# A change to a kernel

A Trainium2 kernel in raw Bass. Each change is traced through the code before it is run; then its result is given, and at the end why.

## The inputs

From the reference program:

~~~python
D_MODEL = 1024
BATCH = 1
SEQ = 256
DEPTH = 2
CTX_LEN = 256
GRID_W = 64
HEAD_DIM = 64
N_GROUPS = 4
GROUP_W = D_MODEL // N_GROUPS
MIX_W = N_GROUPS * GROUP_W
HEADS_PER_GROUP = GROUP_W // HEAD_DIM
CHUNK = 128
DIFF_D = HEAD_DIM // 2
NA_ROWS = 8
NA_COLS = 16
NA_QCOLS = 16
NA_KCOLS = 32
N_EXPERTS = 16
EXPERT_FF = D_MODEL
CAPACITY_FACTOR = 2
ROPE_BASE = 10000.0
EPS = 1e-6
DIFF_Q_BLOCK = 128
A_END = 2 * GROUP_W
B_END = A_END + GROUP_W
C_END = B_END + 3 * GROUP_W
IN_W = C_END + 3 * GROUP_W
N_MIXERS = 2
N_LRU_LAYERS = (DEPTH + 1) // 2
N_POOL_LAYERS = DEPTH // 2
D_FF = 11 * D_MODEL // 4
D_RNN = 5 * D_MODEL // 4
LRU_HEADS = 16
LRU_HEAD_DIM = D_RNN // LRU_HEADS
CONV_WIDTH = 4
LRU_C = 8.0
POOL_WINDOWS = (2, 4, 8, 16)
POOL_GROUPS = len(POOL_WINDOWS)
POOL_GROUP_DIM = D_MODEL // POOL_GROUPS
PLE_DIM = 256
RMS_EPS = 1e-6
_drawn_inputs = setup_inputs
def setup_inputs(seed=0):
    out = dict(first_inputs(seed))
    for name, value in second_inputs(seed + 1).items():
        if name != "x":
            out[name + "_2"] = value
    return out
def setup_inputs(seed=0):
    import zlib
    import numpy as np
    out = dict(_drawn_inputs(seed))
    spreads = {}
    factors = {'norm1_g': 5.895,
     'norm2_g': 5.801,
     'head_out_g': 4.436,
     'sgu_b': 199.858,
     'diff_qn_g': 8.0,
     'diff_kn_g': 8.0,
     'diff_lambda': 3.467,
     'na_qn_g': 8.0,
     'na_kn_g': 8.0,
     'na_rpb': 8.0,
     'lru_conv_b_2': 167.872,
     'lru_b_a_2': 200.0,
     'lru_b_x_2': 200.0,
     'pool_b_2': 56.217,
     'ple_norm_2': 194.432,
     'ffn1_norm_2': 8.0,
     'mix_norm_2': 5.462,
     'lru_w_a_2': 41.592,
     'lru_w_x_2': 23.392,
     'lru_a_param_2': 37.936,
     'pool_scale_2': 6.268,
     'ffn2_norm_2': 8.0,
     'lru_w_in_2': 8.0,
     'lru_conv_w_2': 8.0,
     'lru_w_out_2': 8.0,
     'ple_w_gate_2': 2.841}
    for name, (base, spread) in spreads.items():
        noise = np.random.default_rng([zlib.crc32(name.encode()), seed]).standard_normal(out[name].shape)
        drawn = base * np.exp(spread * noise) if base else spread * noise
        out[name] = jnp.asarray(drawn.astype(out[name].dtype))
    for name, factor in factors.items():
        out[name] = (out[name] * factor).astype(out[name].dtype)
    return out
~~~

## The kernel

This version passes the check below. Parts that the changes do not touch are left out, as marked.

~~~python
from contextlib import ExitStack
import math
import numpy as np
import concourse.bass as bass
from concourse import mybir
F32 = mybir.dt.float32
F32R = mybir.dt.float32r
BF16 = mybir.dt.bfloat16
ALU = mybir.AluOpType
ACT = mybir.ActivationFunctionType
AX = mybir.AxisListType.X
P = 128
# ... lines 13 to 15 left out
LAYERS = 2
POOL_NORM, LAST_NORM = 2 * LAYERS + 4 + 1, 2 * LAYERS + 4 * LAYERS
EPS = 1e-6
HEADS, HEAD = 4, 64
GROUP = HEADS * HEAD
DIFF = HEAD // 2
# ... lines 22 to 24 left out
CAP = 2 * N // EXPERTS
# ... lines 26 to 47 left out
CONST = {"ident": P, "slot_row": CAP, "slot_col": 1, "band_c": P // DIFF, "band_d": P // HEAD, "cos": 4 * DIFF, "sin": 4 * DIFF}
CONST_W = sum(CONST.values())
ATT = {"cs_d": 2 * P, "cos_n": 2 * N, "sin_n": 2 * N, "no_bias": N}
ATT_W = sum(ATT.values())
def columns(parts, name):
    at = 0
    for key, width in parts.items():
        if key == name:
            return slice(at, at + width)
        at += width
    raise KeyError(name)
# ... lines 59 to 68 left out
COUNTS = {
# ... lines 70 to 72 left out
    "qk_turned": 8, "qk_t_act": 4, "qk_t_dve": 4, "sgu_mixed": 1, "sgu_done": 1,
    "fourier_uv": 4, "uv_ready": 4, "fourier_done": 4, "fourier_read": 2,
    "c_bands": 16, "d_bands": 16, "c_scores": 32, "c_max": 32, "c_exp": 32, "c_weights": 16, "c_turned": 16, "c_wt": 16, "c_pv": 16, "c_out": 4,
    "d_scores": 16, "d_max": 16, "d_exp": 16, "d_turned": 16, "d_wt": 16, "d_pv": 16, "d_out": 16,
# ... lines 77 to 85 left out
def before(name, layer):
    return COUNTS[name] * layer
# ... lines 88 to 100 left out
def build(nc, dram, out_t):
    ctx = ExitStack()
    with ctx:
        def sb(name, shape, dt=F32):
            return ctx.enter_context(nc.sbuf_tensor(name, shape, dt))
        sems = {}
        def sem(name):
            if name not in sems:
                sems[name] = ctx.enter_context(nc.semaphore(name))
            return sems[name]
        def large(stack, suffix, dt):
            return [stack.enter_context(nc.sbuf_tensor(name + suffix, shape, dt)) for name, shape in (
# ... lines 113 to 117 left out
        const = sb("const", [P, CONST_W])
# ... lines 119 to 143 left out
        q_band = part(7168, 8192).rearrange("p (b f) -> p b f", b=8)
# ... lines 145 to 148 left out
        qk_t = part(13312, 15360).rearrange("p (b f) -> p b f", b=4)
# ... lines 150 to 161 left out
        def biases(q, h):
            at = rel_bias[:, q, h, :]
            none = 2048 + columns(ATT, "no_bias").start
            return bass.AP(at.tensor, at.offset, [list(at.ap[0]), [none - N * (HEADS * q + h), 2], [1, N]])
        y_sq = att[:, columns(ATT, "cos_n").start:columns(ATT, "sin_n").stop]
# ... lines 167 to 208 left out
        ident = const[:, columns(CONST, "ident")]
        slot_row = const[:, columns(CONST, "slot_row")]
        slot_col = const[:, columns(CONST, "slot_col")]
# ... lines 212 to 217 left out
        Y_PIECES = [(GROUP * i, HEADS, 4 * HEADS * i) for i in range(4)]
# ... lines 219 to 241 left out
        scaled_before = [sum(KT * s for j, (_, s) in enumerate(norms[:i]) if not in_halves(j) and not by_token(j))
# ... lines 243 to 284 left out
        parts_of = [2 if n >= chunk_at["ffn", 0] and f else 1 for n, f in enumerate(halved)]
# ... lines 286 to 297 left out
        for n, floats in enumerate(halved):
# ... lines 299 to 326 left out
        def halve_lead(act, n, j=None):
            for i in range(parts_of[n]) if j is None else (j,):
# ... lines 329 to 331 left out
                act.activation(halves(n)[0][:, at], slot(n)[:, at], ACT.Copy).then_inc(sem("chunk_lead"), 1)
# ... lines 333 to 338 left out
        def units(l):
            return [(q, h) for q in (range(4) if l == 0 else range(2)) for h in range(HEADS)]
        def keys(q):
            return (0, 512) if q < 2 else (256, 256)
        block = ctx.enter_context(nc.Block())
        @block.sync
        def _(sp):
            loaded = sem("setup_loaded")
# ... lines 347 to 349 left out
            sp.dma_start(const[:, :], dram["const"]).then_inc(loaded, 16)
# ... lines 351 to 389 left out
            def load_homes():
                sp.wait_ge(sem("d_pv"), len(units(1)) + before("d_pv", 1))
                for n, i in home_of.items():
# ... lines 393 to 396 left out
                    for j, piece_ in enumerate(HOME_PIECES[i]):
# ... lines 398 to 419 left out
                        load(a + i, "ada_w", SLOT)
                    later_tables()
                else:
                    load(n, "w_in", SLOT)
                for i in range(1, 3):
                    load(n + i, "w_in", SLOT)
                head_tables(l)
                load(n + 3, "w_in", KT * GROUP)
                load(n + 3, "w_in", KT * GROUP, lo=KT * GROUP, first=False)
                load(n + 4, "w_in", KT * GROUP)
                if l == 0:
                    for step in range(1, 5):
                        ada(step)
                for i in range(2):
                    load(chunk_at["w_out", l] + i, "w_out", SLOT)
                if l == 0:
                    for step in range(5, 6):
                        ada(step)
                for e in range(EXPERTS):
                    for c in range(6):
                        if l and e == 0 and c == 3:
                            load_homes()
                        name = ("exp_gate", "exp_up", "exp_down")[c // 2]
                        if expert_chunk(l, e) + c in home_of:
                            read_to[name] += P * SLOT
                        else:
                            load(expert_chunk(l, e) + c, name, SLOT)
                    if l and e == EARLY_PLE:
                        load(chunk_at["ple_proj", 0], "ple_w", 2 * D + 2 * N)
            for l in range(LAYERS):
                ffn(2 * l)
                if l == 0:
                    n = chunk_at["lru", 0]
                    for first, branch in ((n, D_RNN), (n + 5, 0)):
                        for i in range(0, RT, 4):
                            load(first + i // 4, "lru_w", D * min(4, RT - i))
                        if branch:
                            load(n + 3, "lru_w", P * len(PAIRS))
                            load(n + 4, "lru_w", P * len(PAIRS))
                    for i in range(KT // 2):
                        load(n + 8 + i, "lru_w", 2 * RT * P)
                else:
                    load(chunk_at["pool", 0], "pool_w", KT * GROUP + len(POOLS) * WINDOW)
                ffn(2 * l + 1)
                n = chunk_at["ple", l]
                if l:
                    load(chunk_at["ple_proj", l], "ple_w", 2 * D + 2 * N)
                load(n, "ple_w", SLOT)
                load(n + 1, "ple_w", SLOT)
            for lo in (0, KT // 2):
                hi = lo + KT // 2
                sp.wait_ge(sem("norm_scaled"), NORM_END - KT + hi)
# ... lines 472 to 504 stand in the diff
            return part(0, 4096).rearrange("p (k t) -> p k t", k=KT) if i < 4 else \
                part(2560, 4608).rearrange("p (k t) -> p k t", k=KT)
        def norm_pe(pe, release, i):
            width = 2 * N if i == 0 else N
            for lo in range(0, 2 * N, width):
                for k in range(KT):
                    pe.wait_ge(sem("norm_squares"), KT * i + k + 1)
                    mm = pe.matmul(ps[:, 7 if lo else 0, lo:lo + width], mean_w, squares(i)[:, k, lo:lo + width], start=k == 0, stop=k == KT - 1)
                    if k == 0:
                        release(mm)
                mm.then_inc(sem("latent_mean_and_std" if i and lo == 0 else "norm_mean"), 1)
        def norm_mean(pe, release, i):
            pe.wait_ge(sem("square_added"), (KT - 2) * (i - 2 * LAYERS + 1))
            pe.wait_ge(sem("norm_squares"), KT * i + KT)
            out = ps[:, mean_bank(i), 0:N]
            release(pe.matmul(out, mean_w, sq_sum, start=True, stop=False))
            pe.matmul(out, mean_w, squares(i)[:, KT - 1, :], start=False, stop=True).then_inc(sem("norm_mean"), 1)
        def mean_bank(i):
            return 4 if i in (2 * LAYERS + 3, 2 * LAYERS + 7, LAST_NORM) else 0
        def norm_squares(act, i, added):
            width = norms[i][0]
            name, start, tiles = added
            for k in range(KT):
                if k % tiles == 0:
                    act.wait_ge(sem(name), start + k // tiles + 1)
                act.activation(squares(i)[:, k, 0:width], x_res[:, k, 0:width], ACT.Square).then_inc(sem("norm_squares"), 1)
        def norm_act(act, i, rs):
            width = norms[i][0]
            act.wait_ge(sem("norm_mean"), i + 1)
            act.activation(rs[:, 0:width], ps[:, mean_bank(i), 0:width], ACT.Sqrt, bias=eps_col[:, 0:1]).then_inc(sem("norm_std"), 1)
        def norm_act_by_stream(act, i, rs, stream):
            act.wait_ge(*((sem("latent_mean_and_std"), 1) if stream == 0 else (sem("norm_mean"), i + 1)))
            at = slice(N * stream, N * stream + N)
            act.activation(rs[:, at], ps[:, 7 * stream, at], ACT.Sqrt, bias=eps_col[:, 0:1])\
                .then_inc(sem("norm_std" if stream else "latent_mean_and_std"), 1)
        def square(act, i, d):
            act.activation(squares(i)[:, d, :], x_res[:, d, 0:N], ACT.Square).then_inc(sem("norm_squares"), 1)
        def lead(act, d, gain):
            act.activation(h_lead[:, d, :], x_res[:, d, 0:N], ACT.Copy, scale=gain(d)).then_inc(sem("norm_led"), 1)
        def rest(dve, i, d, gain):
            dve.wait_ge(sem("norm_led"), KT * sum(in_halves(j) for j in range(i)) + d + 1)
            dve.scalar_tensor_tensor(h_rest[:, d, :], x_res[:, d, 0:N], gain(d), h_lead[:, d, :],
                                     ALU.mult, ALU.subtract).then_inc(sem("norm_halved"), 1)
        def add_square(dve, i, d, order=range(KT)):
            if d in (0, KT - 1):
                return
            dve.wait_ge(sem("norm_squares"), KT * i + d + 1)
            sums = squares(i)[:, order[0], :] if d == 1 else sq_sum
            dve.tensor_tensor(sq_sum, sums, squares(i)[:, order[d], :], ALU.add).then_inc(sem("square_added"), 1)
            dve.wait_ge(sem("square_added"), (KT - 2) * (i - 2 * LAYERS) + d)
        def norm_gain(name, l):
            g = vec2[:, columns(VEC2, name)]
            return lambda k: g[:, KT * l + k:KT * l + k + 1]
        def head_gain(l):
            return vec1[:, l, columns(VEC1, "head_out_g")]
# ... lines 560 to 570 left out
        def first_lead(act, s, half):
            for k in range(KT // 2 * half, KT // 2 * half + KT // 2):
                act.wait_ge(sem("norm_scaled"), first_order(s, k) + 1)
                act.activation(in_lead[:, k, N * s:N * s + N], in_exact[:, k, N * s:N * s + N], ACT.Copy)\
# ... lines 575 to 597 left out
        def norm_in_dve(dve, link, i, rs, gain, shift):
# ... lines 599 to 606 left out
            for j, (s, k) in enumerate(todo):
# ... lines 608 to 626 left out
        def tokens_of(l, j):
            s, which, a = j // 4, j // 2 % 2, j % 2
            return (which + s) % 2, 2 * s + a, (4, 5, 6, 1, 2, 3, 1, 2)[j]
# ... lines 630 to 649 left out
        @block.tensor
        def _(pe):
# ... lines 652 to 662 left out
            def stay_busy(bank, times):
                one = zeros[:, :]
                four = bass.AP(one.tensor, one.offset, [list(one.ap[0]), [0, 4], list(one.ap[1])])
                for _ in range(times):
# ... lines 667 to 720 left out
            def projection(l):
# ... lines 722 to 728 left out
                def job_product(j, k):
                    c, t, lo, width, _ = jobs[j]
# ... lines 731 to 781 left out
            def fourier_channels(l):
                pe.wait_ge(sem("cs_loaded"), 16 + before("cs_loaded", l))
                tiles = 4 if l == 0 else 2
                pe.wait_ge(sem("qk_t_act"), 2 + before("qk_t_act", l))
                pe.wait_ge(sem("qk_t_dve"), 2 + before("qk_t_dve", l))
                cs = att[:, columns(ATT, "cs_d")]
# ... lines 788 to 792 left out
            def fourier_tokens(l):
# ... lines 794 to 796 left out
                cos_n = att[:, columns(ATT, "cos_n")].rearrange("p (a n) -> p a n", a=2)
                sin_n = att[:, columns(ATT, "sin_n")].rearrange("p (a n) -> p a n", a=2)
                for s in range(2 if l == 0 else 1):
                    if s == 0:
                        pe.wait_ge(sem("sgu_done"), 1 + before("sgu_done", l))
                    for nt in range(2):
                        pe.wait_ge(sem("uv_ready"), 2 * s + 2 + before("uv_ready", l))
                        step = 0
                        for a in range(2):
                            for w, table in enumerate((cos_n, sin_n)):
# ... lines 807 to 819 left out
            def turn_qk(l, which):
                src = (qk_c, qk_d)[which]
                if which == 0:
                    for engine in ("act", "dve"):
                        pe.wait_ge(sem(f"proj_read_{engine}"), sum(j[4] == engine for j in proj_jobs(l)) + before(f"proj_read_{engine}", l))
                pe.wait_ge(sem("qk_ready"), which + 1 + before("qk_ready", l))
                for b in range(4):
# ... lines 827 to 830 left out
                    mm.then_inc(sem("qk_turned"), 1)
            def attention_c(l):
                todo = units(l)
                pe.wait_ge(sem("qk_t_act"), 2 + before("qk_t_act", l))
                pe.wait_ge(sem("qk_t_dve"), 2 + before("qk_t_dve", l))
                def scores(u):
# ... lines 837 to 842 left out
                    pe.wait_ge(sem("c_bands"), u + 1 + before("c_bands", l))
                    for m in range(2):
                        pe.matmul(ps[:, 2 * (u % 3) + m, 0:width], q_band[:, 2 * (u % 4) + m, :],
                                  qk_t[:, 2 + (2 * h + m) // 4, lo:lo + width], start=True, stop=True)\
                            .then_inc(sem("c_scores"), 1)
# ... lines 848 to 851 left out
                for u, (q, h) in enumerate(todo):
# ... lines 853 to 872 left out
            def attention_d(l):
                todo = units(l)
                pe.wait_ge(sem("qk_t_act"), 4 + before("qk_t_act", l))
                pe.wait_ge(sem("qk_t_dve"), 4 + before("qk_t_dve", l))
                def scores(u):
# ... lines 878 to 882 left out
                    pe.wait_ge(sem("d_bands"), u + 1 + before("d_bands", l))
                    pe.matmul(ps[:, u % 3, 0:width], q_band[:, u % 8, :], qk_t[:, 2 + h // 2, lo:lo + width],
                              start=True, stop=True).then_inc(sem("d_scores"), 1)
# ... lines 886 to 895 left out
                for u, (q, h) in enumerate(todo):
# ... lines 897 to 915 left out
            def merge(l):
# ... lines 917 to 920 left out
                for k in range(KT):
# ... lines 922 to 925 left out
                    if k == 4:
                        pe.wait_ge(sem("d_out"), len(units(l)) + before("d_out", l))
# ... lines 928 to 1100 left out
            def experts(l):
# ... lines 1102 to 1104 left out
                for e in range(EXPERTS):
# ... lines 1106 to 1111 left out
                    for which in range(2):
                        for k in range(KT):
                            c = n + 2 * which + k // 4
                            if k % 4 * parts_of[c] % 4 == 0:
                                loaded(pe, c, k % 4 // 2)
                            if k == 0 and which == 0 and e:
                                pe.wait_ge(sem("exp_silu"), e + before("exp_silu", l))
                            if k == 0 and which == 1 and e:
                                pe.wait_ge(sem("exp_hid"), e + before("exp_hid", l))
                            for half in range(2):
                                at = D * (k % 4) + 512 * half
                                mm = expert_product(ps[half * m:half * m + m, which, :], xe[:, k, :], c, at,
# ... lines 1124 to 1126 left out
                        if e == 0 and which < streams:
                            spread_group(l, which)
# ... lines 1129 to 1244 left out
            def lru(norm):
# ... lines 1246 to 1273 left out
                for o in range(RT):
                    mine = [i for i, (a, _) in enumerate(PAIRS) if a == o]
# ... lines 1276 to 1278 left out
                    for which in range(2):
                        for i in mine:
                            mm = pe.matmul(ps[:, 3 + o % 4, N * which:N * which + N],
                                           slot(n + 3 + which)[:, P * i:P * i + P],
# ... lines 1283 to 1374 left out
            pe.wait_ge(sem("setup_loaded"), 16 * 4)
            for l in range(LAYERS):
# ... lines 1377 to 1396 left out
                pe.wait_ge(sem("c_exp"), 2 * len(units(l)) + before("c_exp", l))
# ... lines 1398 to 1416 left out
            for j, d in enumerate(PLE_ORDER):
# ... lines 1418 to 1422 left out
        @block.scalar
        def _(act):
# ... lines 1425 to 1429 left out
            def ada_group(step):
                act.wait_ge(weights_used, chunk_at["ada", step] + 4)
                act.activation(ada_rows, ps[:, 7, :], ACT.Copy).then_inc(sem("ada_rows"), 1)
            def first_ada(half):
                act.wait_ge(weights_used, chunk_at["ada", 0] + 2 * half + 2)
                own = slice(256 * half, 256 * half + 256)
                act.activation(ada_rows[:, own], ps[:, 7, own], ACT.Copy).then_inc(sem("ada_rows"), 1)
            def projection(l, chunks, tiles=range(4)):
                for j, (c, t, lo, width, engine) in enumerate(proj_jobs(l)):
                    if engine != "act" or c not in chunks or t not in tiles:
                        continue
                    act.wait_ge(sem("proj_done"), j + 1 + before("proj_done", l))
                    if c == 2:
                        ins = act.activation(gated[:, t, :], ps[:, j % 6, :], ACT.Gelu_apprx_tanh)
                    elif c < 2:
                        ins = act.activation((qk_c, qk_d)[c][:, t, lo:lo + width], ps[:, j % 6, 0:width], ACT.Copy)
                    else:
                        tokens = 2 * N if l == 0 else N
                        ins = act.activation(fourier_in[:, t, 0:tokens], ps[:, j % 6, 0:tokens], ACT.Copy)
                    ins.then_inc(sem("proj_read_act"), 1)
            def mix_std(lo, hi, width):
                act.activation(mix_ss[:, lo:hi], mix_ss[:, lo:hi], ACT.Sqrt, bias=eps_col[:, 0:1], scale=1.0 / width)\
                    .then_inc(sem("mix_std"), 1)
            def qk_stats(l):
                act.wait_ge(sem("proj_read_act"), 8 + before("proj_read_act", l))
                act.activation(sq_c, qk_c.rearrange("p t f -> p (t f)"), ACT.Square).then_inc(sem("mix_squares"), 1)
                act.wait_ge(sem("mix_sums"), 1 + before("mix_sums", l))
                act.activation(sq_d, qk_d.rearrange("p t f -> p (t f)"), ACT.Square).then_inc(sem("mix_squares"), 1)
                act.wait_ge(sem("mix_sums"), 2 + before("mix_sums", l))
                mix_std(0, 64, DIFF)
                mix_std(64, 96, HEAD)
                halve_lead(act, chunk_at["w_in", l] + 4)
                act.wait_ge(sem("c_normed"), 1 + before("c_normed", l))
                src = qk_c.rearrange("p t f -> p (t f)").rearrange("p (g w e) -> p g w e", w=2, e=8)
                dst = swapped.rearrange("p (g w e) -> p g w e", w=2, e=8)
                for w in range(2):
                    act.activation(dst[:, :, w, :], src[:, :, 1 - w, :], ACT.Copy).then_inc(sem("c_swapped"), 1)
            def gate_stats(l):
                tiles = 4 if l == 0 else 2
                act.wait_ge(sem("proj_read_act"), 8 + tiles + before("proj_read_act", l))
                act.wait_ge(sem("qk_ready"), 1 + before("qk_ready", l))
                act.activation(sq_v[:, 0:GROUP * tiles].rearrange("p (t f) -> p t f", t=tiles),
                               gated[:, 0:tiles, GROUP:2 * GROUP], ACT.Square).then_inc(sem("mix_squares"), 1)
                act.wait_ge(sem("mix_sums"), 3 + before("mix_sums", l))
                mix_std(96, 96 + 4 * tiles, HEAD)
            def read_fourier_uv(l):
                for t in range(4 if l == 0 else 2):
                    act.wait_ge(sem("fourier_uv"), t + 1 + before("fourier_uv", l))
                    if t == 0:
                        act.wait_ge(sem("sgu_done"), 1 + before("sgu_done", l))
                    act.activation(uv_flat[:, t, :], ps[:, t, :], ACT.Copy).then_inc(sem("uv_ready"), 1)
            uv_flat = part(4096, 6144).rearrange("p (t f) -> p t f", t=4)
            def read_qk_t(l, which):
                for b in (0, 2):
# ... lines 1484 to 1489 stand in the diff
                    width = keys(todo[u][0])[1]
                    if u >= 3:
                        act.wait_ge(sem("c_turned"), u - 2 + before("c_turned", l))
                    for m in range(2):
                        i = 2 * u + m
                        act.wait_ge(sem("c_max"), i + 1 + before("c_max", l))
                        act.activation(expo[:, 2 * (u % 3) + m, 0:width], ps[:, 2 * (u % 3) + m, 0:width], ACT.Exp,
                                       bias=c_max[:, i:i + 1], accum_out=c_den[:, i:i + 1]).then_inc(sem("c_exp"), 1)
                act.wait_ge(sem("qk_turned"), 4 + before("qk_turned", l))
                for u in range(3):
                    softmax(u)
                for u, (q, h) in enumerate(todo):
                    width = keys(q)[1]
                    act.wait_ge(sem("c_turned"), u + 1 + before("c_turned", l))
                    if u >= 2:
# ... lines 1505 to 1510 stand in the diff
                todo = units(l)
                def softmax(u):
                    width = keys(todo[u][0])[1]
                    act.wait_ge(sem("d_max"), u + 1 + before("d_max", l))
                    if todo[u][0] < 2:
                        act.activation(expo[:, u % 4, :], expo[:, u % 4, :], ACT.Exp, bias=d_max[:, u:u + 1], scale=-1.0,
                                       accum_out=d_den[:, u:u + 1]).then_inc(sem("d_exp"), 1)
                        return
                    if u >= 4:
                        act.wait_ge(sem("d_turned"), u - 3 + before("d_turned", l))
                    act.activation(expo[:, u % 4, 0:width], ps[:, u % 3, 0:width], ACT.Exp, bias=d_max[:, u:u + 1],
                                   accum_out=d_den[:, u:u + 1]).then_inc(sem("d_exp"), 1)
                softmax(0)
                for u in range(len(todo)):
                    if l == 0 and u in (5, 12):
                        ada_group(3 if u == 5 else 4)
                    if l == 0 and u in (2, 4, 6):
                        y_std(l, u // 2 - 1)
                    if u in (0, 2, 4):
                        y_squares(l, u // 2)
                    if l == 0 and u == len(todo) // 2:
                        halve_lead(act, chunk_at["w_out", l])
                    if u + 1 < len(todo):
                        softmax(u + 1)
                    width = keys(todo[u][0])[1]
                    act.wait_ge(sem("d_turned"), u + 1 + before("d_turned", l))
                    if u >= 2:
# ... lines 1538 to 1543 stand in the diff
                if piece:
                    act.wait_ge(sem("y_sums"), piece + before("y_sums", l))
                if piece == 0:
                    act.wait_ge(sem("sgu_done"), 1 + before("sgu_done", l))
                    act.wait_ge(sem("fourier_read"), tiles // 2 + before("fourier_read", l))
                elif piece == 2:
                    act.wait_ge(sem("c_out"), tiles + before("c_out", l))
                elif piece == 3:
                    act.wait_ge(sem("d_out"), len(units(l)) + before("d_out", l))
                act.activation(y_sq[:, 0:tiles * heads * HEAD].rearrange("p (t f) -> p t f", t=tiles),
                               ycat[:, 0:tiles, lo:lo + heads * HEAD], ACT.Square).then_inc(sem("y_squares"), 1)
            def y_std(l, piece):
                tiles = 4 if l == 0 else 2
                _, heads, at = Y_PIECES[piece]
                act.wait_ge(sem("y_sums"), piece + 1 + before("y_sums", l))
                ss = y_ss[:, at:at + heads * tiles]
                act.activation(ss, ss, ACT.Sqrt, bias=eps_col[:, 0:1], scale=1.0 / HEAD).then_inc(sem("y_std"), 1)
            def lead_of_y(l, tiles_):
                for k in tiles_:
                    act.wait_ge(sem("y_turned"), k + 1 + before("y_turned", l))
                    width = 2 * N if l == 0 else N
                    act.activation(out_lead[:, k, 0:width], ps[:, Y_BANKS[k], 0:width], ACT.Copy,
                                   scale=head_gain(l)[:, k:k + 1]).then_inc(sem("y_t"), 1)
            def route(l):
                tiles = 4 if l == 0 else 2
                act.wait_ge(sem("norm_mean"), 2 * l + 2)
                act.activation(tok_rstd[:, 0:tiles], ps[:, 7, 64:64 + tiles], ACT.Sqrt, bias=eps_col[:, 0:1])\
                    .then_inc(sem("norm_std"), 1)
                act.activation(exp_table, eps_col[:, 0:1], ACT.Exp)
                act.wait_ge(sem("logits_shifted"), 1 + before("logits_shifted", l))
                act.activation(logit[:, 0:EXPERTS * tiles], logit[:, 0:EXPERTS * tiles], ACT.Exp).then_inc(sem("logits_exp"), 1)
                act.wait_ge(sem("tok_rstd"), 1 + before("tok_rstd", l))
                for j in range(2 * tiles):
                    half, t, bank = tokens_of(l, j)
                    act.wait_ge(sem("h_turned"), j + 1 + before("h_turned", l))
                    act.activation(h_tok(l)[:, t, 512 * half:512 * half + 512], ps[:, bank, :], ACT.Copy, scale=tok_rstd[:, t:t + 1])\
                        .then_inc(sem("h_tok_lead"), 1)
                    if j == 5:
                        ada_group(5)
                pick(l, 0)
            def pick(l, half):
                banks = 8 if l == 0 else 4
                for b in range(0, banks, 2):
                    act.wait_ge(sem("gathered"), banks * half + b + 1 + before("gathered", l))
                    out, own = picked_bank(l, b)
                    for k in range(2):
                        col = mod[:, l, 3 * KT + 2 * (b % 4) + k, b // 4:b // 4 + 1]
                        ins = act.activation(out[:, k, :, :], own[:, k, :, :], ACT.Identity, bias=col)
                    ins.then_inc(sem("picked_act"), 1)
            def experts(l):
                m = 2 * CAP if l == 0 else CAP
                streams = m // CAP
                act.wait_ge(sem("spread_rows"), streams + before("spread_rows", l))
                for e in range(EXPERTS):
# ... lines 1598 to 1603 left out
                    if e == 0:
                        for s in range(streams):
                            act.wait_ge(sem("spread"), s + 1 + before("spread", l))
                            act.activation(aff_bc, ps[:, 4:8, 0:N], ACT.Copy).then_inc(sem("aff_copied"), 1)
# ... lines 1608 to 1611 left out
                    act.activation(hid_exp_t[:, 0:8 * m].rearrange("p (b m) -> p b m", b=4), turned, ACT.Copy)\
# ... lines 1613 to 1615 left out
                    for s in range(streams):
                        ins = act.activation((o_lat, o_ctx)[s][32 * j:32 * j + 32, 0:512], ps[32 * s:32 * s + 32, 3, :], ACT.Copy)
                    ins.then_inc(sem("o_read"), 1)
            def ffn_evict(i, c):
# ... lines 1620 to 1623 left out
                act.activation(gates, ps[:, bank:bank + 2, N:2 * N], ACT.Copy).then_inc(sem("ffn_products_rest"), 1)
# ... lines 1625 to 1627 left out
                act.activation(hidden, ps[:, up:up + 2, N:2 * N], ACT.Copy).then_inc(sem("ffn_products_rest"), 1)
# ... lines 1629 to 1631 left out
                act.activation(hid[:, 2 * c:2 * c + 2, 0:N], hidden, ACT.Copy).then_inc(sem("ffn_led"), 1)
# ... lines 1633 to 1636 left out
            def down_rest(i, d):
                if not narrow(i, d):
                    act.wait_ge(sem("ffn_summed"), KT * i + d + 1)
                    act.activation(down_f[:, d % 2, :], ps[:, d, N:2 * N], ACT.Copy).then_inc(sem("ffn_down_rest"), 1)
# ... lines 1641 to 1664 left out
            def lru():
                v = lambda name: vec2[:, columns(VEC2, name)]
# ... lines 1667 to 1681 left out
                for o in range(RT):
                    act.activation(l_a[:, o, :], l_r[:, o, :], ACT.Exp, scale=lru_s[5][:, o:o + 1]).then_inc(sem("lru_a"), 1)
                for o in range(RT):
                    act.activation(l_r[:, o, :], l_r[:, o, :], ACT.Tanh, scale=lru_s[4][:, o:o + 1])\
# ... lines 1686 to 1695 left out
                for o in range(RT):
                    act.wait_ge(sem("lru_out"), o + 1)
                    act.activation(y_lead[:, o, :], l_gate[:, o, :], ACT.Copy).then_inc(sem("lru_led"), 1)
# ... lines 1699 to 1706 left out
            def pool_gains():
                n, gain = chunk_at["pool", 0], norm_gain("mix_norm", 1)
                loaded(act, n)
                for k in range(KT):
                    w = slot(n)[:, GROUP * k:GROUP * k + GROUP]
                    act.activation(w, w, ACT.Copy, scale=gain(k)).then_inc(sem("pool_gained"), 1)
# ... lines 1713 to 1717 left out
            def pooling():
# ... lines 1719 to 1722 left out
                for g in (0, 2):
                    act.wait_ge(sem("pool_mapped"), g + 1)
                    for t in range(2):
                        ins = act.activation(pool_z[:, t, N * g:N * g + N], ps[:, 4 + g, N * t:N * t + N], ACT.Copy,
                                             scale=tok_rstd[:, t:t + 1])
# ... lines 1728 to 1734 left out
            def ple_copies(l):
                for p in range(4):
                    act.wait_ge(sem("ple_proj"), 4 * l + p + 1)
                    act.activation(proj_of(l)[:, 2 * p:2 * p + 2, :], ps[:, 4 + p, :].rearrange("p (d t) -> p d t", d=2), ACT.Copy)\
# ... lines 1739 to 1775 left out
                    act.wait_ge(sem("ple_added"), len(PLE_TILES) * (l + 1))
                    lead(act, 7, gain)
                squares_of(4)
                if following:
                    halve_lead(act, following[1])
            act.wait_ge(sem("setup_loaded"), 16 * 4)
            act.wait_ge(sem("cond_ready"), 1)
            act.activation(cond[:, :, 0:2], cond_in[:, :, :], ACT.Silu).then_inc(sem("cond_ready"), 1)
            act.wait_ge(sem("setup_made"), SETUP["memsets"])
            for l in range(LAYERS):
                if l:
                    act.activation(exp_table, eps_col[:, 0:1], ACT.Sqrt)
                norm_squares(act, 2 * l, ("moe_added", LAST_GROUP + before("moe_added", l - 1), 1) if l else ("setup_loaded", 16 * 4 - 1, KT))
                n, shift = chunk_at["w_in", l], mod[:, l, 0:KT, :]
                if l == 0:
                    act.activation(exp_table, eps_col[:, 0:1], ACT.Sqrt)
                    halve_lead(act, n, 0)
                    norm_act(act, 0, rstd)
                    first_ada(0)
                    first_lead(act, 0, 0)
                    halve_lead(act, n, 1)
                    first_lead(act, 1, 0)
                    first_ada(1)
                    first_lead(act, 0, 1)
                    halve_lead(act, n + 1)
                    first_lead(act, 1, 1)
                    projection(l, (0,))
                    halve_lead(act, n + 2)
                    projection(l, (1,))
                else:
                    norm_act_by_stream(act, 2, rstd, 0)
                    halve_lead(act, n, 1)
                    norm_in_lead(act, 2, shift, (0,), range(2))
                    norm_act_by_stream(act, 2, rstd, 1)
                    norm_in_lead(act, 2, shift, (0,), range(2, KT))
                    halve_lead(act, n + 1)
                    norm_in_lead(act, 2, shift, (1,))
                    projection(l, (0, 1), range(2))
                    halve_lead(act, n + 2)
                    projection(l, (0, 1), range(2, 4))
                halve_lead(act, n + 3)
                if l == 0:
                    act.wait_ge(sem("setup_made"), SETUP["lru_abs"])
                    act.activation(lru_s[1][:, :], lru_s[0][:, :], ACT.Exp, scale=-1.0).then_inc(sem("lam_exp"), 1)
                act.wait_ge(sem("lam_sum"), l + 1)
                act.activation(lam_sum, lam_sum, ACT.Exp).then_inc(sem("lam_exp"), 1)
                qk_stats(l)
                projection(l, (2,))
                gate_stats(l)
                projection(l, (4,))
                read_qk_t(l, 0)
                if l == 0:
# ... lines 1828 to 1836 stand in the diff
                if l:
                    for piece in range(3):
                        y_std(l, piece)
                    y_squares(l, 3)
                    y_std(l, 3)
                    lead_of_y(l, range(KT))
                else:
                    act.activation(exp_table, eps_col[:, 0:1], ACT.Sqrt)
                    y_squares(l, 3)
                    lead_of_y(l, (0, 1))
                    y_std(l, 3)
                    lead_of_y(l, range(2, KT))
                halve_lead(act, chunk_at["w_out", l] + 1)
                norm_squares(act, 2 * l + 1, ("mix_added", before("mix_added", l), 1))
                route(l)
                experts(l)
                if l == 0:
                    halve_lead(act, chunk_at["w_in", 1], 0)
            n, gain, start = chunk_at["ffn", 0], norm_gain("ffn1_norm", 0), LAST_GROUP + before("moe_added", 1)
            halve_lead(act, n, 0)
            for d in range(KT):
                act.wait_ge(sem("moe_added"), start + d + 1)
                lead(act, d, gain)
                if d == 1:
                    halve_lead(act, n, 1)
            for d in range(KT):
                square(act, 2 * LAYERS, d)
            halve_lead(act, n + 1)
            f = [chunk_at["ffn", i] for i in range(2 * LAYERS)]
            ffn(0, 4, norm_gain("mix_norm", 0), (chunk_at["lru", 0], chunk_at["lru", 0] + 1))
            lru()
            ffn(1, 6, norm_gain("ple_norm", 0), (chunk_at["ple", 0], chunk_at["ple", 0] + 1))
            ple(0, 7, norm_gain("ffn1_norm", 1), (f[2], f[2] + 1))
            ffn(2, 8, None, (f[3],))
            pooling()
            ffn(3, 10, norm_gain("ple_norm", 1), (chunk_at["ple_proj", 1], chunk_at["ple", 1]))
            ple(1, 11, None, ())
            norm_act(act, LAST_NORM, rstd2)
        @block.vector
        def _(dve):
            count = [0]
            def link(ins):
                count[0] += 1
                ins.then_inc(sem("dve_chain"), 1)
                dve.wait_ge(sem("dve_chain"), count[0])
            def bc(ap, n):
                return bass.AP(ap.tensor, ap.offset, [list(x) for x in ap.ap] + [[0, n]])
            def bc_mid(ap, n):
                a = [list(x) for x in ap.ap]
                return bass.AP(ap.tensor, ap.offset, a[:-1] + [[0, n]] + a[-1:])
            def ada_group(step):
                l, i = divmod(step, 3)
# ... lines 1889 to 1898 left out
            def first_ada(half):
# ... lines 1900 to 1912 left out
                g = vec1[:, 0, columns(VEC1, "norm1_g")][:, own]
                link(dve.scalar_tensor_tensor(gain1[:, own, :], mod[:, 0, KT + 4 * half:KT + 4 * half + 4, :], 1.0, bc(g, 2),
                                              ALU.add, ALU.mult))
            def gains(l, which):
                dst, at, name = ((gain1, KT, "norm1_g"), (gain2, 4 * KT, "norm2_g"))[which]
                g = vec1[:, l, columns(VEC1, name)]
                link(dve.scalar_tensor_tensor(dst[:, :, :], mod[:, l, at:at + KT, :], 1.0, bc(g, 2), ALU.add, ALU.mult))
            def head_gains(l):
                lam_init = 0.8 - 0.6 * math.exp(-0.3 * l)
                hg = vec1[:, l, columns(VEC1, "head_out_g")][:, 4:6]
                link(dve.tensor_scalar(hg, hg, 1.0 - lam_init, None, ALU.mult))
            def row_constants(l):
                lam_init = 0.8 - 0.6 * math.exp(-0.3 * l)
                dve.wait_ge(sem("rows_loaded"), 32 + before("rows_loaded", l))
                for dst, table, name in ((rope_cos, "cos", "c_gain"), (rope_sin, "sin", "c_gain_swapped")):
                    t = const[:, columns(CONST, table)].rearrange("p (t d) -> p t d", t=4)
                    g = rows[:, columns(ROWS, name)].rearrange("p (w d) -> p w d", w=2)
# ... lines 1930 to 1932 left out
                lam = rows[:, columns(ROWS, "lambda")].rearrange("p (a b d) -> p a b d", a=2, b=2)
# ... lines 1934 to 1940 left out
            def projection(l):
                for j, (c, t, lo, width, engine) in enumerate(proj_jobs(l)):
# ... lines 1943 to 1950 left out
            def qk_norms(l):
# ... lines 1952 to 1955 left out
                for lo, groups, scale in ((0, 8, DIFF ** -0.5), (64, 4, HEAD ** -0.5)):
                    q = mix_ss[:, lo:lo + 8 * groups].rearrange("p (t w g) -> p t w g", t=4, w=2)[:, :, 0, :]
                    link(dve.tensor_scalar(q, q, scale, None, ALU.mult))
# ... lines 1959 to 1973 left out
                g = rows[:, columns(ROWS, "d_gain")].rearrange("p (w d) -> p w d", w=2)
# ... lines 1975 to 1987 left out
            def spatial_gating(l):
# ... lines 1989 to 1991 left out
                b = vec1[:, l, columns(VEC1, "sgu_b")]
# ... lines 1993 to 2003 left out
            def read_qk_t(l, which):
                for b in (1, 3):
                    dve.wait_ge(sem("qk_turned"), 4 * which + b + 1 + before("qk_turned", l))
                    width = 512 if l == 0 or b >= 2 else N
                    dve.tensor_copy(qk_t[:, b, 0:width], ps[:, b, 0:width]).then_inc(sem("qk_t_dve"), 1)
            def attention_c(l):
                todo = units(l)
                def maxima(u):
                    width = keys(todo[u][0])[1]
                    for m in range(2):
                        i = 2 * u + m
                        dve.wait_ge(sem("c_scores"), i + 1 + before("c_scores", l))
# ... lines 2016 to 2036 left out
                for u, (q, h) in enumerate(todo):
# ... lines 2038 to 2044 left out
            def attention_d(l):
                todo = units(l)
                def maximum(u):
                    width = keys(todo[u][0])[1]
                    dve.wait_ge(sem("d_scores"), u + 1 + before("d_scores", l))
# ... lines 2050 to 2084 left out
            def y_sums(l, piece):
                tiles = 4 if l == 0 else 2
                _, heads, at = Y_PIECES[piece]
# ... lines 2088 to 2318 left out
            def softplus_abs():
                a = vec2[:, columns(VEC2, "a_param")]
# ... lines 2321 to 2324 left out
            def softplus_rate():
# ... lines 2326 to 2338 left out
                link(dve.tensor_tensor(pool_bias, vec2[:, columns(VEC2, "pool_b")], vec2[:, columns(VEC2, "pool_scale")], ALU.mult))
            def lru():
                v = lambda name: vec2[:, columns(VEC2, name)]
# ... lines 2342 to 2410 left out
            def pooling():
# ... lines 2412 to 2428 left out
                scale, following = vec2[:, columns(VEC2, "pool_scale")], norm_gain("ffn2_norm", 1)
                for d in range(KT):
# ... lines 2431 to 2434 left out
                    dve.scalar_tensor_tensor(x, ps[:, d // 2, N * (d % 2):N * (d % 2) + N], scale[:, d:d + 1], x,
# ... lines 2436 to 2491 left out
            dve.wait_ge(sem("setup_loaded"), 16 * 4)
# ... lines 2493 to 2581 left out
            final = vec2[:, columns(VEC2, "final_norm")]
# ... lines 2583 to 2590 left out
def host_constants():
    f = np.float32
    tok = np.arange(N)
    const = {
# ... lines 2595 to 2598 left out
    const["band_c"] = np.kron(np.eye(P // DIFF), np.ones((DIFF, 1)))
    const["band_d"] = np.kron(np.eye(P // HEAD), np.ones((HEAD, 1)))
# ... lines 2601 to 2607 left out
    const["cos"] = cos.transpose(1, 0, 2).reshape(P, 4 * DIFF)
    const["sin"] = sin.transpose(1, 0, 2).reshape(P, 4 * DIFF)
    turn = 2 * np.pi * np.outer(tok, tok) / N
    scale = 1.0 / math.sqrt(N * HEAD)
# ... lines 2612 to 2615 left out
    att = {
        "no_bias": np.zeros((P, N)),
        "cos_n": on_partitions(np.cos(turn) * scale),
        "sin_n": on_partitions(-np.sin(turn) * scale),
# ... lines 2620 to 2626 left out
    return {
        "router_sum": np.concatenate([np.eye(EXPERTS, dtype=f), np.zeros((32 - EXPERTS, EXPERTS), f)] * 4),
        "const": packed(const, CONST), "att": packed(att, ATT),
        "expand": np.ascontiguousarray(expand.reshape(64, 512)),
    }
def host_layout(a):
# ... lines 2633 to 2664 left out
    def ffn_pieces(i):
        l, which = divmod(i, 2)
        gate, up, down = (a[f"ffn{which + 1}_w_{w}_2"][l] for w in ("gate", "up", "down"))
# ... lines 2668 to 2736 left out
~~~

## The check

Each version is built for the chip and then run in the instruction-level simulator with its race detector on. The run must end, and the outputs must be finite and agree with the reference within bounds. A version can fail by a data race, a semaphore race, a deadlock, NaN or inf, wrong values, a read of memory that it has not written, or a refusal by the build. The simulator fills memory that was never written with NaN and refuses most reads of bytes that still belong to an earlier tile. The race detector takes semaphore waits and drains, with what follows from them, as order. Queue order serves between TensorE's matmuls and transposes, except in the row-tile case below; on another engine it does not order a compute instruction's write after an earlier compute instruction's read, whatever the distance. It also counts as data races, when nothing orders them, two engines on one PSUM bank and 32-partition quadrant, reads included; two matmuls from different row tiles of one tiling mode into one bank and quadrant; and two Pool instructions in which different Q7 cores both read or both write the same 16 partitions, the cores being counted from each operand's start partition. A wait on an engine's compute instruction covers its earlier compute instructions. Most reads of SBUF or PSUM bytes last written under another tensor's name are refused, padding included.

## Change 1, to the kernel above

~~~diff
--- before.py
+++ after.py
@@ -472,33 +472,6 @@
                 sp.dma_start(out_t[:, N * lo:N * hi].rearrange("p (k t) -> p k t", k=KT // 2), h_buf[:, lo:hi, 0:N])\
                     .then_inc(sem("out_stored"), 16)
             sp.wait_ge(sem("out_stored"), 32)
-        @block.gpsimd
-        def _(pool):
-            for l in range(LAYERS):
-                if l == 0:
-                    pool.wait_ge(sem("setup_loaded"), 16 * 4)
-                pool.wait_ge(sem("qk_t_act"), 1 + before("qk_t_act", l))
-                pool.wait_ge(sem("qk_t_dve"), 1 + before("qk_t_dve", l))
-                band = const[:, columns(CONST, "band_c")]
-                for u, (q, h) in enumerate(units(l)):
-                    if u == 0:
-                        pool.wait_ge(sem("qk_turned"), 4 + before("qk_turned", l))
-                    if u >= 4:
-                        pool.wait_ge(sem("c_scores"), 2 * (u - 3) + before("c_scores", l))
-                    for m in range(2):
-                        g = 2 * h + m
-                        ins = pool.tensor_scalar(q_band[:, 2 * (u % 4) + m, :], qk_t[:, g // 4, P * q:P * q + P],
-                                                 band[:, g % 4:g % 4 + 1], None, ALU.mult)
-                    ins.then_inc(sem("c_bands"), 1)
-                pool.wait_ge(sem("qk_t_act"), 3 + before("qk_t_act", l))
-                pool.wait_ge(sem("qk_t_dve"), 3 + before("qk_t_dve", l))
-                pool.wait_ge(sem("c_scores"), 2 * len(units(l)) + before("c_scores", l))
-                band = const[:, columns(CONST, "band_d")]
-                for u, (q, h) in enumerate(units(l)):
-                    if u >= 8:
-                        pool.wait_ge(sem("d_scores"), u - 7 + before("d_scores", l))
-                    pool.tensor_scalar(q_band[:, u % 8, :], qk_t[:, h // 2, P * q:P * q + P],
-                                       band[:, h % 2:h % 2 + 1], None, ALU.mult).then_inc(sem("d_bands"), 1)
         def squares(i):
             if i == 3:
                 return part(0, 2048).rearrange("p (k t) -> p k t", k=KT)
@@ -1484,6 +1457,33 @@
                     act.wait_ge(sem("qk_turned"), 4 * which + b + 1 + before("qk_turned", l))
                     width = 512 if l == 0 or b >= 2 else N
                     act.activation(qk_t[:, b, 0:width], ps[:, b, 0:width], ACT.Copy).then_inc(sem("qk_t_act"), 1)
+            def c_bands(l, which):
+                band = const[:, columns(CONST, "band_c")]
+                for u in which:
+                    q, h = units(l)[u]
+                    if u == 0:
+                        act.wait_ge(sem("qk_turned"), 4 + before("qk_turned", l))
+                        act.wait_ge(sem("qk_t_act"), 2 + before("qk_t_act", l))
+                        act.wait_ge(sem("qk_t_dve"), 1 + before("qk_t_dve", l))
+                    if u >= 4:
+                        act.wait_ge(sem("c_scores"), 2 * (u - 3) + before("c_scores", l))
+                    for m in range(2):
+                        g = 2 * h + m
+                        ins = act.activation(q_band[:, 2 * (u % 4) + m, :], qk_t[:, g // 4, P * q:P * q + P], ACT.Copy,
+                                             scale=band[:, g % 4:g % 4 + 1])
+                    ins.then_inc(sem("c_bands"), 1)
+            def d_bands(l, which):
+                band = const[:, columns(CONST, "band_d")]
+                for u in which:
+                    q, h = units(l)[u]
+                    if u == 0:
+                        act.wait_ge(sem("qk_t_act"), 4 + before("qk_t_act", l))
+                        act.wait_ge(sem("qk_t_dve"), 3 + before("qk_t_dve", l))
+                        act.wait_ge(sem("c_scores"), 2 * len(units(l)) + before("c_scores", l))
+                    if u >= 8:
+                        act.wait_ge(sem("d_scores"), u - 7 + before("d_scores", l))
+                    act.activation(q_band[:, u % 8, :], qk_t[:, h // 2, P * q:P * q + P], ACT.Copy,
+                                   scale=band[:, h % 2:h % 2 + 1]).then_inc(sem("d_bands"), 1)
             def attention_c(l):
                 todo = units(l)
                 def softmax(u):
@@ -1505,6 +1505,8 @@
                         act.wait_ge(sem("c_pv"), u - 1 + before("c_pv", l))
                     act.activation(w_t[:, u % 2, 0:width // P, :].rearrange("p k f -> p (k f)"), ps[:, 6, 0:width],
                                    ACT.Copy).then_inc(sem("c_wt"), 1)
+                    if u + 4 < len(todo):
+                        c_bands(l, (u + 4,))
                     if u + 3 < len(todo):
                         softmax(u + 3)
             def attention_d(l):
@@ -1538,6 +1540,8 @@
                         act.wait_ge(sem("d_pv"), u - 1 + before("d_pv", l))
                     act.activation(w_t[:, u % 2, 0:width // P, :].rearrange("p k f -> p (k f)"), ps[:, 4 + u % 2, 0:width],
                                    ACT.Copy).then_inc(sem("d_wt"), 1)
+                    if u + 6 < len(todo):
+                        d_bands(l, (u + 6,))
             def y_squares(l, piece):
                 tiles = 4 if l == 0 else 2
                 lo, heads, _ = Y_PIECES[piece]
@@ -1828,9 +1832,11 @@
                     ada_group(1)
                 else:
                     halve_lead(act, chunk_at["w_out", l])
+                c_bands(l, range(4))
                 read_fourier_uv(l)
                 attention_c(l)
                 read_qk_t(l, 1)
+                d_bands(l, range(6))
                 if l == 0:
                     ada_group(2)
                 attention_d(l)
~~~

### Trace

1. The diff, hunk by hunk.
   - Hunk 1 deletes the whole `@block.gpsimd` body: Pool's writes to `q_band`, its reads of `qk_t` and `const`, its increments of `c_bands` and `d_bands`, and its waits.
   - Hunk 2 adds ScalarE functions `c_bands(l, which)` and `d_bands(l, which)`, on the same buffers and semaphores, as `activation(... ACT.Copy, scale=...)`.
   - Hunk 3 calls `c_bands(l, (u + 4,))` in ScalarE's `attention_c`, after the `c_wt` copy and before `softmax(u + 3)`.
   - Hunk 4 calls `d_bands(l, (u + 6,))` at the end of each trip of `attention_d`.
   - Hunk 5 calls `c_bands(l, range(4))` before `read_fourier_uv(l)` and `d_bands(l, range(6))` after `read_qk_t(l, 1)`.

2. Operands. `ACT.Copy` with a `[P, 1]` SBUF scale is already built in `lead_of_y` and `pool_gains`. By the Trainium skill's page on ScalarE, an ACTIVATE computes `func(scale * in + bias)` with a per-partition scale allowed, so the product with a 0/1 band column is that of `ALU.mult`. Input and output are SBUF tiles of P columns, so no PSUM bank is touched. Copy is also a filler function in every table set. Indices: `g` runs 0 to 7, `g // 4` is 0 or 1; `h // 2` is 0 or 1.

3. Does the scale column have its bytes when ScalarE reads it? Pool waited `setup_loaded` for 64 at layer 0. ScalarE has `act.wait_ge(sem("setup_loaded"), 16 * 4)` before its layer loop, so the removed wait has its equal.

4. First read of `qk_t` for the C bands. Tile 0 is written by ScalarE's `read_qk_t(l, 0)` at b = 0, tile 1 by VectorE at b = 1. ScalarE's trips b = 0 and 2 raise `qk_t_act` to 2; the new wait asks 2 + 4l. VectorE's b = 1 raises `qk_t_dve` to 1; the wait asks 1 + 4l. Thus the same-engine read after write has a semaphore rather than queue order, and the cross-engine one too.

5. What occupied `q_band` (7168 to 8192 of the shared region) before? The aliases are in left-out lines. Pool's waits were `qk_t_act` 1, `qk_t_dve` 1 and `qk_turned` 4; the new ones are 2, 1 and 4. ScalarE's own earlier accesses to these bytes are covered by its wait on its own `qk_t_act`, which comes after them. No coverage is weakened.

6. Could those three waits stop ScalarE for ever before `read_fourier_uv`? ScalarE supplies `qk_t_act` itself just earlier. The following `read_fourier_uv` already waits for `fourier_uv`, and TensorE's `fourier_channels` first waits `qk_t_dve` 2, a stronger demand. ScalarE produces nothing between the new waits and that one except bands, so nothing is newly withheld.

7. C slots by hand, 16 units at l = 0. The initial call writes units 0 to 3 into slots 0,1 to 6,7; `c_bands` becomes 4. Trip u = 0 writes unit 4 into slots 0,1 after `c_scores >= 2`, meaning both products of unit 0 are done. Trip 5 writes unit 9 into slots 2,3 after `c_scores >= 12`, covering unit 5. Trip 11 writes unit 15, slots 6,7, after 24, covering unit 11. From trip 12 nothing is added. The write after the earlier write is ordered too, since those scores waited for `c_bands`. The increment sits on the second of two instructions and covers the first.

8. Does the C loop wait in a circle? Trip u starts with `c_turned >= u + 1`, by which time units 0 to u + 3 have bands. `softmax(u + 3)` needs scores of u + 3, whose bands came in trip u - 1, or in the initial call for u = 0. `c_bands(u + 4)` needs only scores of u, which preceded its turning. The scores use three bank pairs, `2 * (u % 3) + m`, and unit u + 3 can enter only after unit u's exponent is read. TensorE's exact sequence is left out; that it demands no unit u + 4 before unit u turns is likely, not shown. At l = 1, 8 units: trips 0 to 3 add units 4 to 7, with `before` = 16 for bands.

9. Overwriting `qk_t` in `read_qk_t(l, 1)`: ScalarE writes b = 0 and VectorE b = 1, the tiles the bands read. Both wait on `qk_turned` for the second turning. TensorE's placement of that turning is left out; the link from band reads to it runs through `c_bands` and the scores, exactly the semaphores Pool used, so moving the reader changes no edge of the chain. On ScalarE itself this chain also supplies the order that its queue would not supply for a write after a read.

10. D, first trips. `d_bands(range(6))` waits `qk_t_act` 4 (ScalarE's own b = 0 and 2 of the second reading), `qk_t_dve` 3 (VectorE's b = 1), and all 32 `c_scores` at l = 0 (16 at l = 1). These free the C slots and give the D queries. Slots 0 to 5 are then written and `d_bands` is 6.

11. Could the wait for `qk_t_dve` 3 hold back `ada_group(2)` that VectorE needs first? VectorE's b = 1 copy waits only `qk_turned` 6. VectorE's main sequence is left out, so whether its own `ada_group(2)` comes before that copy is unsettled; ScalarE reads its half of the turning before its `ada_group(2)`, which agrees with the harmless order, and nothing printed shows the other.

12. D steady state. Trip 2 writes unit 8, slot 0, after `d_scores >= 1`; trip 9 writes unit 15, slot 7, after `d_scores >= 8`, covering unit 7. At trip u bands exist through u + 5, while `softmax(u + 1)` needs only unit u + 1 and `ps[:, u % 3]` bounds the look-ahead near u + 3. At l = 1 units 6 and 7 come in trips 0 and 1, with no reuse wait. No circle appears.

13. Crossing to layer 1: the slots of layer 0's D scores are freed before `qk_turned >= 12`, raised by TensorE after them in its queue. Each band semaphore now has ScalarE as its sole incrementer, and absolute bases 16l equal the layer-0 totals. Nothing else printed belonged to Pool's removed block.

14. The riskiest new access is the reuse of `q_band` slots by the same engine that feeds the softmax; `act.wait_ge(sem("c_scores"), 2 * (u - 3) + ...)` closes the overwrite, and the four-unit lead closes the circle. The remaining doubt is left-out TensorE and VectorE ordering. The forecast is a pass.

Verdict before the run: it passes the check (chance of passing: 87 in 100).

### Result

The version passed the check.

## Why change 1 passed

A near version failed with a data race:

~~~text
RaceCondition: Single-core race (core 0)
WRITE(arena) without proper synchronization with prior op READ(arena) which is PE instruction #2808, but this WRITE is only synchronized with PE instructions through #2805.
Prior Instruction I-4238 :  PE Matmult out=[dt.float32@ps_set+1792:[[4096, 128], [1, 128]]] in=[dt.float32@const_set:[[423, 128], [1, 128]], dt.float32@arena_set+7552:[[16384, 128], [1, 128]]] start_tensor_calc=True stop_tensor_calc=True is_transpose=True tile_size=(128, 128) tile_position=(0, 0) 
[cut]
~~~

From that version to this one:

~~~diff
--- before.py
+++ after.py
@@ -1463,4 +1463,5 @@
                     q, h = units(l)[u]
                     if u == 0:
+                        act.wait_ge(sem("qk_turned"), 4 + before("qk_turned", l))
                         act.wait_ge(sem("qk_t_act"), 2 + before("qk_t_act", l))
                         act.wait_ge(sem("qk_t_dve"), 1 + before("qk_t_dve", l))
~~~

The place most easily broken is the first write of layer-1 C bands into `q_band`, columns 7168 to 8192 of the arena. The near version lacks only `act.wait_ge(sem("qk_turned"), 4 + before("qk_turned", l))`. Its message names a write to the arena unordered with PE instruction #2808, a transposing Matmult reading arena 7552 to 7680, inside the `q_band` range; the writer was synchronized with PE only through #2805. The writer is not named, but the one differing line guards the first `c_bands` writes, and the read range is slot 3 (7552 to 7680), which u = 1 writes with m = 1 under the waits taken at u = 0.

Without that line ScalarE holds, at layer 1, only `qk_turned` 3 beyond layer 0's count, from its b = 2 copy (4·0 + 2 + 1). VectorE's `qk_t_dve` 1 comes from b = 1 and implies only `qk_turned` 2. At layer 1 the fourth turning, b = 3, is not covered, and its transposes may still read the arena. The message agrees: the transpose's output at `ps` + 1792 = 3·512 + 256 lies in bank 3, the bank of b = 3. The wait for 4 covers all four. The deciding rule comes from the check and message: a cross-engine write after a read needs a semaphore that covers the reader. The line that issues the transposes is left out; the removed Pool block carried the same wait.

On a chip. No chip run of this version is shown, and a pass in the simulator leaves that open.

The trace in hindsight. The forecast was right. Step 5 decided it, but only partly: it listed `qk_turned` 4 as kept and concluded no coverage is weakened, without computing that ScalarE's own copies reach only 3 and VectorE's b = 1 only 2, so that the wait carries weight. It named aliases as left out. Step 14's "The riskiest new access is the reuse of `q_band` slots" ranks a lesser place: the near version's failing access was the first fill over transposing reads. Recounts of steps 4, 7, 10 and 12 hold. Steps 8, 9, 11 and 12 rested on left-out TensorE or VectorE lines; the pass settles those doubts for the simulator.

To carry over. When band writes move from Pool to ScalarE over a region that TensorE's transposes read, count which transposes the new engine's waits cover: copies of b = 0 and 2 prove three, not four.
